# A change to a kernel

A Trainium2 kernel in raw Bass. Each change is traced through the code before it is run; then its result is given, and at the end why.

## The inputs

From the reference program:

~~~python
D_MODEL = 1024
BATCH = 1
SEQ = 1024
DEPTH = 1
N_META = 16
EPS = 1e-6
MLA_HEADS = 8
Q_LORA_RANK = 384
KV_LORA_RANK = 256
QK_NOPE_DIM = 128
QK_ROPE_DIM = 64
V_HEAD_DIM = 128
MLA_WIDTH = MLA_HEADS * V_HEAD_DIM
ROPE_THETA = 10000.0
Q_BLOCK = 128
HGRN_KEY_DIM = 128
HGRN_HEADS = D_MODEL // HGRN_KEY_DIM
HGRN_VAL_DIM = D_MODEL // HGRN_HEADS
HGRN_K_WIDTH = HGRN_HEADS * HGRN_KEY_DIM
HGRN_V_WIDTH = HGRN_HEADS * HGRN_VAL_DIM
CHUNK = 64
SUB_CHUNK = 16
N_SUB = CHUNK // SUB_CHUNK
HGRN_PAD = CHUNK - N_META
D_FF = -(-8 * D_MODEL // (3 * 256)) * 256
IN_SIZES = [Q_LORA_RANK, KV_LORA_RANK, QK_ROPE_DIM,
            HGRN_K_WIDTH, HGRN_K_WIDTH, HGRN_K_WIDTH, HGRN_V_WIDTH, HGRN_V_WIDTH,
            D_MODEL, D_MODEL]
IN_WIDTH = int(sum(IN_SIZES))
IN_SPLIT = [int(v) for v in np.cumsum(IN_SIZES)[:-1]]
kernel_name = "hybrid_mla_hgrn2_gated_encoder"
_drawn_inputs = setup_inputs
def setup_inputs(seed: int = 0) -> dict:
    key = jax.random.key(seed)
    ks = jax.random.split(key, 20)
    f32 = jnp.float32
    nrm = lambda k, shape, fan_in: jax.random.normal(k, shape, f32) * fan_in ** -0.5
    gain = lambda k, shape: 1.0 + 0.02 * jax.random.normal(k, shape, f32)
    return {
        "x": jax.random.normal(ks[0], (BATCH, SEQ, D_MODEL), f32),
        "meta_tokens": jax.random.normal(ks[1], (N_META, D_MODEL), f32),
        "g_mix_pre": gain(ks[2], (DEPTH, D_MODEL)),
        "w_in": nrm(ks[3], (DEPTH, D_MODEL, IN_WIDTH), D_MODEL),
        "g_cq": gain(ks[4], (DEPTH, Q_LORA_RANK)),
        "g_ckv": gain(ks[5], (DEPTH, KV_LORA_RANK)),
        "w_uq": nrm(ks[6], (DEPTH, Q_LORA_RANK, MLA_HEADS * (QK_NOPE_DIM + QK_ROPE_DIM)), Q_LORA_RANK),
        "w_ukv": nrm(ks[7], (DEPTH, KV_LORA_RANK, MLA_HEADS * (QK_NOPE_DIM + V_HEAD_DIM)), KV_LORA_RANK),
        "lb_logits": 0.1 * jax.random.normal(ks[8], (DEPTH + 1, 2, HGRN_K_WIDTH), f32),
        "g_hgrn": gain(ks[9], (DEPTH, HGRN_VAL_DIM)),
        "w_o": nrm(ks[10], (DEPTH, D_MODEL, D_MODEL), D_MODEL),
        "g_mix_post": gain(ks[11], (DEPTH, D_MODEL)),
        "g_ffn_pre": gain(ks[12], (DEPTH, D_MODEL)),
        "w_gate": nrm(ks[13], (DEPTH, D_MODEL, D_FF), D_MODEL),
        "w_up": nrm(ks[14], (DEPTH, D_MODEL, D_FF), D_MODEL),
        "w_down": nrm(ks[15], (DEPTH, D_FF, D_MODEL), D_FF),
        "g_ffn_post": gain(ks[16], (DEPTH, D_MODEL)),
    }
def setup_inputs(seed=0):
    import zlib
    import numpy as np
    out = dict(_drawn_inputs(seed))
    spreads = {}
    factors = {'meta_tokens': 2.798,
     'g_cq': 8.0,
     'g_ckv': 8.0,
     'lb_logits': 22.475,
     'g_hgrn': 25.128,
     'g_mix_post': 3.428,
     'g_ffn_pre': 3.474,
     'g_ffn_post': 17.473}
    for name, (base, spread) in spreads.items():
        noise = np.random.default_rng([zlib.crc32(name.encode()), seed]).standard_normal(out[name].shape)
        drawn = base * np.exp(spread * noise) if base else spread * noise
        out[name] = __import__('jax').numpy.asarray(drawn.astype(out[name].dtype))
    for name, factor in factors.items():
        out[name] = (out[name] * factor).astype(out[name].dtype)
    return out
~~~

## The kernel

This version passes the check below. Parts that the changes do not touch are left out, as marked.

~~~python
from contextlib import ExitStack
import numpy as np
import concourse.bass as bass
from concourse import mybir
F32 = mybir.dt.float32
F32R = mybir.dt.float32r
U32 = mybir.dt.uint32
ACT = mybir.ActivationFunctionType
ALU = mybir.AluOpType
AX = mybir.AxisListType
P = 128
D = 1024
SEQ = 1024
META = 16
L = SEQ + META
ROW = 64
LP = -(-L // ROW) * ROW
RAW = -(-6 * L // ROW) * ROW
EPS = 1e-6
KT = D // P
# ... lines 21 to 23 left out
SM_SCALE = (P + ROPE) ** -0.5
D_FF = 2816
FT = D_FF // P
CH = 128
NCH = SEQ // CH
SUB = 32
QUARTER = D // 4
HALF = 512
GC = HALF // CH
TT = SEQ // P
CHUNKS2 = [(0, HALF), (HALF, HALF)]
CHUNKS3 = [(0, 384), (384, 384), (768, 272)]
IN_HGRN = ["ff", "fb", "q", "hg", "gh", "ga"]
class At:
# ... lines 38 to 42 left out
    def index(self):
        return self.base if self.j is None else self.j * self.step + self.base
class Signal:
    def __init__(self, sem, per):
        self.sem, self.per = sem, per
    def wait(self, eng, at, k, lag=0):
# ... lines 49 to 52 left out
        eng.wait_ge(self.sem, n)
def three(pe, out, wh, wl, xh, xl, start, stop):
    pe.matmul(out, wh, xh, start=start, stop=False)
    pe.matmul(out, wh, xl, start=False, stop=False)
    return pe.matmul(out, wl, xh, start=False, stop=stop)
class Weights:
    def __init__(self, t, sb):
        self.raw, self.hi, self.lo = (sb(f"w_{n}", [P, 2 * KT * P], dt)
                                      for n, dt in (("raw", F32), ("hi", F32R), ("lo", F32R)))
        self.sem_in = [Signal(t.sem(f"w_in{i}"), 3 * 16) for i in range(2)]
        self.hi_done, self.lo_done = Signal(t.sem("w_hi_done"), 6), Signal(t.sem("w_lo_done"), 6)
    def of_part(self):
        return [x[:].rearrange("p (k m) -> p k m", k=KT) for x in (self.raw, self.hi, self.lo)]
    def of_blocks(self):
        return (*self.blocks(), self.sem_in, self.hi_done, self.lo_done)
    def blocks(self):
        return [[x[:, i * KT * P:(i + 1) * KT * P].rearrange("p (k m) -> p k m", k=KT) for i in range(2)]
                for x in (self.raw, self.hi, self.lo)]
    def halves_of_second(self):
        return [[x[:, KT * P + i * HALF:KT * P + (i + 1) * HALF] for i in range(2)]
                for x in (self.raw, self.hi, self.lo)]
def normalize_and_values(nc, t, hn_hi, hn_lo, weights):
    with ExitStack() as c:
# ... lines 76 to 83 stand in the diff
        block_raw, block_hi, block_lo, block_in, block_hi_done, block_lo_done = weights.of_blocks()
# ... lines 85 to 129 stand in the diff
                    sp.wait_ge(v_copied, n + 1)
# ... lines 131 to 138 stand in the diff
                    sp.wait_ge(v_out[i], 16 * (len(units) // 2))
# ... lines 140 to 182 stand in the diff
                act.wait_ge(lb_diff, 1)
# ... lines 184 to 206 stand in the diff
            @block.gpsimd
# ... lines 208 to 221 stand in the diff
                    pool.wait_ge(block_hi_done.sem, i + 1)
                    pool.tensor_tensor(block_lo[i], block_raw[i], block_hi[i].bitcast(F32), ALU.subtract
# ... lines 224 to 257 stand in the diff
    def __init__(self, chunks, banks):
        self.chunks, self.banks = chunks, banks
        self.after = [sum(len(x) for x in chunks[:s + 1]) for s in range(6)]
    def first(self, s):
        return self.after[s] - len(self.chunks[s])
    def part_of(self, e):
        return next(s for s in range(6) if e < self.after[s])
OF_HEAD = Projections([CHUNKS3 if n == "ff" else CHUNKS2 for n in IN_HGRN], [0, 1, 2, 3] + [0, 1, 2] * 3)
OF_LATENTS = Projections([CHUNKS2 if n == "cq" else CHUNKS3 for n, _ in LATENTS], [0, 1, 2] * 5)
N_PROJ = OF_HEAD.after[-1]
def projections(p):
    return OF_LATENTS if p.j is None and p.base == HEADS else OF_HEAD
PE_STEPS = [(36, "turn", 0), (38, "turn", 1), (39, "updates", 0), (40, "turn", 2), (42, "updates", 1),
            (43, "turn", 3), (45, "turn", 4), (47, "updates", 2), (51, "inside", 0), (53, "updates", 3),
            (57, "updates", 4), (60, "inside", 1), (66, "outputs", 0), (71, "inside", 2), (75, "norm_sum", 0),
            (78, "inside", 3), (85, "outputs", 1), (90, "norm_sum", 1)]
ACT_STEPS = [("weight", 1), ("sigmoids", 0), ("chunk", 0), ("chunk", 1), ("weight", 2), ("ends_exp", 0),
             ("chunk", 2), ("chunk", 3), ("ends_exp", 1), ("ends_copy", 0), ("ends_copy", 1), ("ends_copy", 2),
# ... lines 276 to 290 left out
def hgrn_heads(nc, t, hn_hi, hn_lo, weights):
    with ExitStack() as c:
        def sb(name, shape, dt=F32):
            return c.enter_context(nc.sbuf_tensor(name, shape, dt))
        w_raw, w_hi, w_lo, w_in, w_hi_done, w_lo_done = weights.of_blocks()
        raw = {n: t.raw[:, s * L:s * L + (L if n == "ff" else SEQ)] for s, n in enumerate(IN_HGRN)}
        cum, sub, key = ([sb(f"{n}_f", [P, LP])[:, 0:L], sb(f"{n}_b", [P, SEQ])[:]] for n in ("cum", "sub", "key"))
        q, gate = sb("q", [P, SEQ]), sb("gate", [P, SEQ])
        FACTORS = 6 * HALF
        factor = [sb("factor_f", [P, FACTORS]), sb("factor_b", [P, FACTORS])]
        ends = [factor[d][:, 0:L if d == FWD else SEQ] for d in (FWD, BWD)]
        ends_t = [sb(f"ends_t{d}", [P, NCH, P]) for d in (FWD, BWD)]
        ends_meta_t = sb("ends_meta_t", [META, P])
        state = [sb(f"state{d}", [P, NCH, P]) for d in (FWD, BWD)]
        scores, diagonal = sb("scores", [P, GC, P]), sb("diagonal", [P, GC, P])
        values = sb("values_h", [P, TT + 1, P])
        square = sb("o_square", [P, HALF])
        rs = square
# ... lines 309 to 311 left out
        scan_mask = sb("scan_mask", [P, L], mybir.dt.uint8)
        bank = [c.enter_context(nc.psum_tensor(f"h_bank{i}", [P, HALF], F32)) for i in range(8)]
        ends_bank, in_bank, o_bank, u_bank = bank[4:8]
# ... lines 315 to 330 left out
        def iterations(eng, both):
            both(At(0), None)
            both(At(1), At(0))
            with eng.Fori(0, HEADS - 2) as j:
# ... lines 335 to 343 left out
        def place(dd, name, g=0):
            a = {"q64": 0, "k64": 256, "q128": 512, "k128": 768, "q32": 1024, "k32": 1536, "q0": 2048 + g * HALF}[name]
            n = 256 if name in ("q64", "k64", "q128", "k128") else HALF
            return factor[dd][:, a:a + n]
        def in_time(dd, ap):
            return ap if dd == FWD else ap[:, ::-1]
        with nc.Block() as block:
            @block.sync
            def _(sp):
                def load(p, s):
                    w_hi_done.wait(sp, p, s - 1)
                    w_lo_done.wait(sp, p, s - 1)
                    sp.dma_start(w_raw[s % 2][:], dram_block(t.d["w_hgrn"], p.index() * 6 + s)
                                 ).then_inc(w_in[s % 2].sem, 16)
                def both(p, h):
                    for s in range(6):
                        if more(p, s + 1):
                            load(p, s + 1)
                        if h is not None and s == 1:
# ... lines 363 to 365 left out
                            hi = h.index()
                            sp.dma_start(values[:, 0:TT, :], t.d_v[:, 0:TT, bass.ts(hi, P)]).then_inc(v_in.sem, 16)
                            sp.dma_start(values[0:META, TT, :],
                                         t.d_v[0:META, TT, bass.ts(hi, P)]).then_inc(v_in.sem, 16)
                            sig_done.wait(sp, h, 6)
                            sp.dma_start(dram_head(t.d_ga, hi), raw["ga"][:]).then_inc(ga_out.sem, 16)
                        if h is not None and s == 5:
                            store_r(h, 0)
                def store_r(h, g, lag=0):
                    r_done.wait(sp, h, 2 * g + 2, lag)
                    sp.dma_start(dram_head(t.d_r, h.index() - lag)[:, g * HALF:(g + 1) * HALF],
# ... lines 377 to 389 left out
            def _(act):
                def sigmoids(h, _):
# ... lines 392 to 395 left out
                    for n in IN_HGRN:
                        dst = {"q": q, "hg": gate}.get(n, raw[n])
                        act.activation(dst[:], raw[n][:], ACT.Sigmoid).then_inc(sig_done.sem, 1)
                    act.preload_act_table_set("natural_log_exp_and_others")
                    for dd, n in ((FWD, "ff"), (BWD, "fb")):
                        sig_done.wait(act, h, dd + 1)
                        hh = h.index() + dd * HEADS
                        act.activation(sub[dd][:], raw[n][:], ACT.Ln, bias=t.lb[:, bass.ds(hh, 1)],
                                       scale=t.omlb[:, bass.ds(hh, 1)]).then_inc(g_done.sem, 1)
                def ends_act(h, dd):
                    ends_dif.wait(act, h, dd + 1)
                    edge = cum[dd][:, CH - 1:SEQ:CH] if dd == FWD else cum[dd][:, 0:SEQ:CH]
                    act.activation(decay[dd][:], edge, ACT.Exp).then_inc(ends_exp.sem, 1)
                    act.activation(ends[dd], ends[dd], ACT.Exp).then_inc(ends_exp.sem, 1)
                def ends_copy(h, i):
                    ends_turned.wait(act, h, i + 1)
                    if i == 0:
                        act.copy(ends_meta_t[:], ends_bank[0:META, 0:P]).then_inc(ends_copied.sem, 1)
                        return
                    dd, g = TURNS[i - 1]
                    act.copy(ends_t[dd][:, g * GC:(g + 1) * GC, :],
                             ends_bank[:].rearrange("p (u d) -> p u d", u=GC)).then_inc(ends_copied.sem, 1)
                def factors_act(h, i):
# ... lines 419 to 424 left out
                    act.activation(place(dd, "q0", g), cum[dd][:, lo:lo + HALF], ACT.Exp).then_inc(fac_exp.sem, 1)
                def norm_square(h, g):
# ... lines 427 to 431 left out
                    act.activation(square[:], o_bank[:], ACT.Square).then_inc(o_squared.sem, 1)
                def norm_rs(h, g):
                    o_summed.wait(act, h, g + 1)
                    act.activation(rs[:], u_bank[:], ACT.Ln, bias=t.gain("eps", 0),
                                   scale=1.0 / P).then_inc(rs_done.sem, 1)
                    rs_done.wait(act, h, 2 * g + 1)
                    act.activation(rs[:], rs[:], ACT.Exp, scale=-0.5).then_inc(rs_done.sem, 1)
                def weight_hi(p, s):
                    w_in[s % 2].wait(act, p, 16 * (s // 2 + 1))
                    proj_done.wait(act, p, projections(p).after[s - 2] if s >= 2 else 0)
                    act.copy(w_hi[s % 2][:], w_raw[s % 2][:]).then_inc(w_hi_done.sem, 1)
                def copy_chunk(p, h, e):
# ... lines 444 to 459 left out
                    act.copy(t.raw[:, s * L + a:s * L + a + w],
                             bank[made.banks[e]][:, 0:w]).then_inc(proj_copied.sem, 1)
# ... lines 462 to 476 left out
            def _(dve):
                def keys(h, dd):
                    sig_done.wait(dve, h, dd + 1)
                    hh = h.index() + dd * HEADS
                    dve.tensor_scalar(key[dd][:], raw["ff" if dd == FWD else "fb"][:], t.momlb[:, bass.ds(hh, 1)],
                                      t.omlb[:, bass.ds(hh, 1)], ALU.mult, ALU.add).then_inc(key_done.sem, 1)
                def queries(h, _):
                    sig_done.wait(dve, h, 3)
                    dve.tensor_tensor(q[:], q[:], raw["q"][:], ALU.mult).then_inc(q_done.sem, 1)
                def gates(h, _):
                    sig_done.wait(dve, h, 5)
                    dve.tensor_tensor(gate[:], gate[:], raw["hg"][:], ALU.mult).then_inc(gate_done.sem, 1)
                    gate_done.wait(dve, h, 1)
                    dve.scalar_tensor_tensor(out=gate[:], in0=gate[:], scalar=t.gain("hgrn", 0), in1=raw["gh"][:],
                                             op0=ALU.mult, op1=ALU.mult).then_inc(gate_done.sem, 1)
# ... lines 492 to 536 left out
                def factors_multiply(h, i):
# ... lines 538 to 541 left out
                    for span in (64, 128):
                        n = HALF // span
                        for name, src, second in ((f"q{span}", q, dd == FWD), (f"k{span}", key[dd], dd == BWD)):
                            dst = place(dd, name).rearrange("p (n l) -> p n l", n=n)
                            dve.tensor_tensor(dst, dst, spans(src, lo, n, span, second), ALU.mult)
                    for name, src in (("q0", q), ("q32", q), ("k32", key[dd])):
                        at = place(dd, name, g)
                        last = dve.tensor_tensor(at, at, src[:, lo:lo + HALF], ALU.mult)
# ... lines 550 to 571 left out
                def keep(h, i):
# ... lines 573 to 582 left out
                    src = in_bank[:].rearrange("p (u t) -> p u t", u=GC)
                    last = keep_where("mask_f" if dd == FWD else "mask_b", scores, src)
                    if dd == BWD:
                        last = keep_where("ident", diagonal, src)
# ... lines 587 to 605 left out
                def weight_lo(p, s):
                    w_hi_done.wait(dve, p, s + 1)
                    dve.tensor_tensor(w_lo[s % 2][:], w_raw[s % 2][:], w_hi[s % 2][:].bitcast(F32),
                                      ALU.subtract).then_inc(w_lo_done.sem, 1)
# ... lines 610 to 621 left out
            def _(pe):
                def turn(h, i):
# ... lines 624 to 632 left out
                    for u in range(GC):
                        a = (g * GC + u) * CH
                        last = pe.transpose(ends_bank[:, u * P:(u + 1) * P], ends[dd][:, a:a + CH],
                                            t.const("ident"))
                    last.then_inc(ends_turned.sem, 1)
                def updates(h, i):
# ... lines 639 to 647 left out
                    for u in range(GC):
                        ch = g * GC + u
                        last = pe.matmul(u_bank[:, u * P:(u + 1) * P], ends_t[dd][:, ch, :], values[:, ch, :],
                                         start=True, stop=True)
                    last.then_inc(u_done.sem, 1)
                def inside(h, i):
# ... lines 654 to 663 left out
                    for span in (128, 64):
                        half = span // 2
                        for n in range(HALF // span):
# ... lines 667 to 670 left out
                            last = pe.matmul(in_bank[keys:keys + half, queries:queries + half],
# ... lines 672 to 674 left out
                def outputs(h, g):
# ... lines 676 to 681 left out
                    for u in range(GC):
                        ch, a = g * GC + u, slice(u * CH, (u + 1) * CH)
                        pe.matmul(o_bank[:, a], values[:, ch, :], scores[:, u, :], start=True, stop=False)
                        for dd in (FWD, BWD):
                            last = pe.matmul(o_bank[:, a], state[dd][:, ch, :], place(dd, "q0", g)[:, a],
# ... lines 687 to 694 left out
                def project(p, h, s):
                    made = projections(p)
                    w_lo_done.wait(pe, p, s + 1)
                    for i, (a, w) in enumerate(made.chunks[s]):
# ... lines 699 to 706 left out
                        for k in range(KT):
                            last = three(pe, out, w_hi[s % 2][:, k, :], w_lo[s % 2][:, k, :], hn_hi[:, k, a:a + w],
# ... lines 709 to 728 left out
TAIL = HALF // 2
HEAD = L - TAIL
# ... lines 731 to 734 left out
class Latents:
    def __init__(self, t, weights, memory, semaphores):
        def sb(name, shape, dt=F32):
            return memory.enter_context(t.nc.sbuf_tensor(name, shape, dt))
# ... lines 739 to 750 left out
def latents(nc, t, lat):
    with ExitStack() as c:
        def sb(name, shape, dt=F32):
            return c.enter_context(nc.sbuf_tensor(name, shape, dt))
# ... lines 755 to 758 left out
        TILES = [("ckv", 0), ("ckv", 1), ("cq", 0), ("cq", 1), ("cq", 2)]
        width = {"ckv": L, "cq": SEQ, "kr": L}
        chunks = {"ckv": CHUNKS3, "cq": CHUNKS2}
        raw = {x: t.raw[:, s * L:s * L + width[x[0]]] for s, x in enumerate(LATENTS)}
        square = {x: sb(f"l_square_{x[0]}{x[1]}", [P, width[x[0]]]) for x in TILES}
        rs = {n: sb(f"rs_{n}", [P, width[n]]) for n in ("ckv", "cq")}
        hi, lo = ({n: lat.parts[n, x] for n in ("ckv", "cq")} for x in ("hi", "lo"))
        turned = sb("kr_turned", [P, L])
        stage = [sb(f"mv_stage{i}", [P, HALF]) for i in range(2)]
        bank = [c.enter_context(nc.psum_tensor(f"l_bank{i}", [P, HALF], F32)) for i in range(8)]
        sum_banks = {"cq": bank[3:5], "ckv": bank[5:8]}
        sem = t.sem
        w_in, table_in = [sem(f"lw_in{i}") for i in range(2)], sem("table_in")
        w_hi_done, w_lo_done = sem("lw_hi_done"), sem("lw_lo_done")
        squared = {x: sem(f"squared_{x[0]}{x[1]}") for x in TILES}
        summed = {n: sem(f"summed_{n}") for n in rs}
        rs_done = {n: sem(f"rs_done_{n}") for n in rs}
        scaled, hi_done, lo_done = ([{n: sem(f"{e}_{n}") for n in width} for e in ("scaled", "hi_done", "lo_done")])
        turned_done, folded, padded = sem("kr_turned_done"), sem("kr_folded"), sem("latents_padded")
        v_done, v_copied = sem("mv_done"), sem("mv_copied")
        v_out = [sem(f"mv_out{i}") for i in range(2)]
        units = [(half, tile) for half in range(2) for tile in range(TT + 1)]
# ... lines 781 to 898 left out
def attention_heads(nc, t, weights, lat, used):
    with ExitStack() as c:
        def sb(name, shape, dt=F32):
            return c.enter_context(nc.sbuf_tensor(name, shape, dt))
# ... lines 903 to 913 left out
        TILES, QS = TT + 1, HALF // P
# ... lines 915 to 928 left out
        s_bank = [c.enter_context(nc.psum_tensor(f"a_scores{i}", [P, 2 * HALF], F32)) for i in range(2)]
        bank = [c.enter_context(nc.psum_tensor(f"a_bank{i}", [P, HALF], F32)) for i in range(4)]
        tail_bank, turn_bank, o_bank = bank[0], bank[1:3], bank[3]
        first, second = s_bank[0][:, 0:HALF], s_bank[0][:, HALF:2 * HALF]
        PIECES = [("k", 2 * QT, KVT, ckv, a, w, out) for (a, w), out in zip(KEYS, (first, second, tail_bank[:]))]
# ... lines 934 to 1012 left out
                    pool.tensor_tensor(v["lo", par][:], v_raw, v["hi", par][:].bitcast(F32), ALU.subtract
                                       ).then_inc(v_lo_done.sem, 1)
# ... lines 1015 to 1040 left out
                        act.copy(k_nope["hi", par][:, key_at(a, w)], src[:, 0:w]).then_inc(piece_hi.sem, 1)
# ... lines 1042 to 1045 left out
                    act.copy(q_nope["hi", half][:], src).then_inc(piece_hi.sem, 1)
                def fold_high(p, half):
                    fold_done.wait(act, p, half + 1)
                    act.copy(q_rope["hi", half][:], o_bank[:]).then_inc(fold_hi.sem, 1)
# ... lines 1050 to 1053 left out
                    act.copy(v["hi", par][:], v_raw).then_inc(v_hi_done.sem, 1)
# ... lines 1055 to 1113 left out
                        dve.tensor_tensor(k_nope["lo", par][:, key_at(a, w)], src[:, 0:w],
                                          k_nope["hi", par][:, key_at(a, w)].bitcast(F32),
                                          ALU.subtract).then_inc(piece_read.sem, 1)
# ... lines 1117 to 1119 left out
                        dve.tensor_tensor(q_nope["lo", half][:], src, q_nope["hi", half][:].bitcast(F32),
                                          ALU.subtract).then_inc(piece_read.sem, 1)
# ... lines 1122 to 1128 left out
                    dve.tensor_tensor(q_rope["lo", half][0:ROPE, :], o_bank[0:ROPE, :],
                                      q_rope["hi", half][0:ROPE, :].bitcast(F32), ALU.subtract
                                      ).then_inc(fold_lo.sem, 1)
# ... lines 1132 to 1168 left out
                    dve.tensor_tensor(lat.mixed_parts["lo"][:, k, :], lat.mixed_first[:, k, :],
                                      lat.mixed_parts["hi"][:, k, :].bitcast(F32), ALU.subtract).then_inc(first_lo, 1)
# ... lines 1171 to 1321 left out
def output_and_ffn(nc, t, weights, mixed_first, mixed_out):
    with ExitStack() as c:
        def sb(name, shape, dt=F32):
            return c.enter_context(nc.sbuf_tensor(name, shape, dt))
# ... lines 1326 to 1330 left out
        ffn_in = {(0, "hi"): sb("ffn_in0_hi", [P, KT, HALF], F32R)}
        w_raw, w_hi, w_lo = weights.blocks()
        square = [sb(f"f_square{i}", [P, HALF]) for i in range(2)]
        rs, silu = sb("f_rs", [P, HALF]), sb("silu", [P, HALF])
# ... lines 1335 to 1347 left out
        bank = [c.enter_context(nc.psum_tensor(f"f_bank{i}", [P, HALF], F32)) for i in range(8)]
        gate_bank, up_bank, y_bank, sum_bank, rs_bank = bank[4], bank[5], bank[6:8], bank[2], bank[0]
# ... lines 1350 to 1353 left out
        MP_ = KT // 2
# ... lines 1355 to 1359 left out
        sem = t.sem
        w_in = [sem(f"fw_in{i}") for i in range(2)]
        w_hi_done, w_lo_done = sem("fw_hi_done"), sem("fw_lo_done")
        OUT_BLOCKS = 2 * KT
        FFN_BLOCKS = 2 * FT + 3 * KT
# ... lines 1365 to 1367 left out
            sem(f"out_{n}") for n in ("done", "copied", "squared", "added", "summed", "rs"))
# ... lines 1369 to 1378 left out
        zeroed, summed, rs_done = sem("sum_zeroed"), sem("f_summed"), sem("f_rs_done")
        f_scaled, out_added, stored = sem("f_scaled"), sem("result_added"), sem("result_stored")
        h2_in = [sem(f"h2_in{i}") for i in range(2)]
        MP = KT // 2
# ... lines 1383 to 1451 left out
                def load_x(s, first, n):
                    sp.dma_start(x_res[:, first:first + n, :], t.d["x"][:, first:first + n, s * HALF:(s + 1) * HALF]
                                 ).then_inc(x_in, 16)
# ... lines 1455 to 1509 left out
                def weight_lo(count, i):
                    pool.wait_ge(w_hi_done, count)
                    pool.tensor_tensor(w_lo[i][:], w_raw[i][:], w_hi[i][:].bitcast(F32),
                                       ALU.subtract).then_inc(w_lo_done, 1)
# ... lines 1514 to 1559 left out
                def inverse_rms(s):
                    act.wait_ge(summed, s + 1)
                    if s:
                        act.wait_ge(f_scaled, s * KT)
                    else:
                        act.wait_ge(o_scaled, 2 * KT)
                    act.activation(rs_bank[:], sum_bank[:], ACT.Ln, bias=t.gain("eps", 0), scale=1.0 / D
                                   ).then_inc(rs_done, 1)
                    act.wait_ge(rs_done, 2 * s + 1)
                    act.activation(rs_bank[:], rs_bank[:], ACT.Exp, scale=-0.5).then_inc(rs_done, 1)
# ... lines 1570 to 1599 left out
                def normed_hi(m):
                    act.wait_ge(n_done, m + 1)
                    act.copy(acts[0]["hi"][:, m, :], normed[m % 2]).then_inc(n_hi, 1)
# ... lines 1603 to 1669 left out
                        dve.tensor_tensor(hidden["lo"][:, f, :], prod[:].unsqueeze(1),
                                          hidden["hi"][:, f, :].bitcast(F32), ALU.subtract
                                          ).then_inc(hid_lo.sem, 1)
# ... lines 1673 to 1705 left out
                    dve.tensor_tensor(acts[s]["lo"][:, m, :], normed[i].unsqueeze(1),
                                      acts[s]["hi"][:, m, :].bitcast(F32), ALU.subtract).then_inc(n_lo, 1)
# ... lines 1708 to 1799 left out
                        ins = three(pe, out[:], w_hi[slot][:, k, :], w_lo[slot][:, k, :], x["hi"][:, tile[k], :],
                                    x["lo"][:, tile[k], :], first and k == 0, last and k == n - 1)
# ... lines 1802 to 1871 left out
    def sem(self, name):
        handle = self.sems.enter_context(self.nc.semaphore(name))
        self.taken.append(handle)
        return handle
    def gain(self, name, k):
        a = GAINS[name] + k
        return self.gains[:, a:a + 1]
    def const(self, name):
        i = [n for n, _ in CONSTS].index(name)
        return self.consts[:, i * P:(i + 1) * P]
# ... lines 1882 to 1887 left out
N_GAINS = _at
# ... lines 1889 to 1900 left out
def bass_hybrid_encoder_layer(nc, d, out):
    with ExitStack() as ctx:
# ... lines 1903 to 1907 left out
        t.d_mixed = nc.dram_tensor("mixed", (HEADS, P, HALF), F32, kind="Internal").ap()
        t.d_h2 = nc.dram_tensor("h2", (P, KT, SEQ), F32, kind="Internal").ap()
# ... lines 1910 to 1913 left out
        t.gains = ctx.enter_context(nc.sbuf_tensor("gains", [P, N_GAINS], F32))
        t.lb = ctx.enter_context(nc.sbuf_tensor("lb", [P, 2 * HEADS], F32))
        t.omlb = ctx.enter_context(nc.sbuf_tensor("one_minus_lb", [P, 2 * HEADS], F32))
# ... lines 1917 to 1919 left out
        with nc.sbuf_tensor("raw", [P, RAW], F32) as raw:
            t.raw = raw
            with nc.sbuf_tensor("hn_hi", [P, KT, LP], F32R) as hi, nc.sbuf_tensor("hn_lo", [P, KT, LP], F32R) as lo:
# ... lines 1923 to 1942 left out
    at = np.cumsum([0, Q_RANK, KV_RANK, ROPE] + [D] * 7)
# ... lines 1944 to 1971 left out
        np.full((P, 1), EPS, np.float32)], axis=1)
# ... lines 1973 to 1985 left out
~~~

## The check

Each version is built for the chip and then run in the instruction-level simulator with its race detector on. The run must end, and the outputs must be finite and agree with the reference within bounds. A version can fail by a data race, a semaphore race, a deadlock, NaN or inf, wrong values, a read of memory that it has not written, or a refusal by the build. The simulator fills memory that was never written with NaN and refuses most reads of bytes that still belong to an earlier tile. The race detector takes semaphore waits and drains, with what follows from them, as order. Queue order serves between TensorE's matmuls and transposes, except in the row-tile case below; on another engine it does not order a compute instruction's write after an earlier compute instruction's read, whatever the distance. It also counts as data races, when nothing orders them, two engines on one PSUM bank and 32-partition quadrant, reads included; two matmuls from different row tiles of one tiling mode into one bank and quadrant; and two Pool instructions in which different Q7 cores both read or both write the same 16 partitions, the cores being counted from each operand's start partition. A wait on an engine's compute instruction covers its earlier compute instructions. Most reads of SBUF or PSUM bytes last written under another tensor's name are refused, padding included.

## Change 1, to the kernel above

~~~diff
--- before.py
+++ after.py
@@ -76,8 +76,8 @@
         def sb(name, shape, dt=F32):
             return c.enter_context(nc.sbuf_tensor(name, shape, dt))
         X = sb("X", [P, KT, L])
-        square = [t.raw[:, i * L:(i + 1) * L] for i in range(2)]
-        square_sum, rs = t.raw[:, 2 * L:3 * L], t.raw[:, 3 * L:4 * L]
+        square = [t.raw[:, i * L:(i + 1) * L] for i in range(4)]
+        square_sum, rs = t.raw[:, 4 * L:5 * L], t.raw[:, 5 * L:6 * L]
         first_slot = weights.of_part()
         vw_raw, vw_hi, vw_lo = ([first_slot[i], sb(f"vw_{n}", [P, KT, QUARTER], dt)[:]]
                                 for i, (n, dt) in enumerate((("raw", F32), ("hi", F32R), ("lo", F32R))))
@@ -85,45 +85,56 @@
         stage = [sb(f"v_stage{i}", [P, QUARTER]) for i in range(2)]
         meta_hi, meta_lo = sb("meta_hi", [P, KT, P], F32R), sb("meta_lo", [P, KT, P], F32R)
         logits = sb("logits", [P, 2, 2 * HEADS])
+        UNITS = TT + 1
+        token_rs = sb("token_rs", [P, 2 * UNITS])
         BANKS = 7
         bank = [c.enter_context(nc.psum_tensor(f"n_bank{i}", [P, HALF], F32)) for i in range(BANKS)]
+        sum_bank = c.enter_context(nc.psum_tensor("n_sums", [P, HALF], F32))
         sem = t.sem
-        consts_in, lb_in = sem("consts_in"), sem("lb_in")
+        gains_in, consts_in, lb_in = sem("gains_in"), sem("consts_in"), sem("lb_in")
         x_in = [sem(f"x_in{k}") for k in range(KT)]
         vw_in = [sem(f"vw_in{i}") for i in range(2)]
-        squared, added, summed, rs_ready = sem("squared"), sem("added"), sem("summed"), sem("rs_ready")
-        scaled, hi_done, padded = sem("scaled"), sem("hn_hi_done"), sem("hn_padded")
-        lo_done = {"dve": sem("hn_lo_by_dve"), "pool": sem("hn_lo_by_pool")}
+        x_hi, x_lo, squared, added = sem("x_hi_done"), sem("x_lo_done"), sem("squared"), sem("added")
+        token_summed, token_rs_done = sem("token_summed"), sem("token_rs_done")
+        summed, rs_ready, gained = sem("summed"), sem("rs_ready"), sem("x_gained")
+        scaled, hn_hi_done, hn_lo_done, padded = sem("scaled"), sem("hn_hi_done"), sem("hn_lo_done"), sem("hn_padded")
         lb_diff, lb_sig = sem("lb_diff"), sem("lb_sig")
         vw_hi_done, vw_lo_done = sem("vw_hi_done"), sem("vw_lo_done")
         v_done, v_copied = sem("v_done"), sem("v_copied")
         v_out = [sem(f"v_out{i}") for i in range(2)]
-        units = [(part, tile) for part in range(4) for tile in range(TT + 1)]
-        LO_BY_POOL = [3, 5, 7]
-        LO_BY_DVE = [k for k in range(KT) if k not in LO_BY_POOL]
-        def wait_lo(eng, k):
-            if k in LO_BY_POOL:
-                eng.wait_ge(lo_done["pool"], LO_BY_POOL.index(k) + 1)
-            else:
-                eng.wait_ge(lo_done["dve"], LO_BY_DVE.index(k) + 1)
-        def make_lo(eng, k):
-            by = "pool" if k in LO_BY_POOL else "dve"
-            eng.wait_ge(scaled, k + 1)
-            eng.wait_ge(hi_done, k + 1)
-            eng.tensor_tensor(hn_lo[:, k, :], X[:, k, :], hn_hi[:, k, :].bitcast(F32), ALU.subtract
-                              ).then_inc(lo_done[by], 1)
+        units = [(part, tile) for part in range(4) for tile in range(UNITS)]
+        PIECE = [slice(i * KT // 2, (i + 1) * KT // 2) for i in range(2)]
+        def pieces(part):
+            return 2 if part == 0 else part + 2
+        def tokens(tile):
+            return slice(tile * P, min((tile + 1) * P, L))
+        def place(n):
+            if n < BANKS:
+                return bank[n][:, 0:QUARTER]
+            if n < UNITS:
+                return bank[n - 2][:, QUARTER:2 * QUARTER]
+            return bank[(n - UNITS) % BANKS][:, 0:QUARTER]
         with nc.Block() as block:
             @block.sync
             def _(sp):
-                for k in range(KT):
+                def load_x(k):
                     sp.dma_start(X[:, k, :], t.d["x"][:, k, :]).then_inc(x_in[k], 16)
+                def load_first(i):
+                    sp.dma_start(vw_raw[0][:, PIECE[i], :], t.d["vw"][0][:, PIECE[i], :]).then_inc(vw_in[0], 16)
+                sp.dma_start(t.gains[:], t.d["gains"]).then_inc(gains_in, 16)
+                load_x(0)
+                load_first(0)
+                load_x(1)
+                load_x(2)
+                load_first(1)
+                for k in range(3, KT):
+                    load_x(k)
                 sp.dma_start(t.consts[:], t.d["consts"]).then_inc(consts_in, 16)
-                sp.dma_start(t.gains[:], t.d["gains"]).then_inc(consts_in, 16)
                 sp.dma_start(logits[:], t.d["logits"]).then_inc(lb_in, 16)
-                for part in range(4):
+                for part in range(1, 4):
                     if part >= 2:
-                        sp.wait_ge(vw_hi_done, part - 1)
-                        sp.wait_ge(vw_lo_done, part - 1)
+                        sp.wait_ge(vw_hi_done, pieces(part - 2))
+                        sp.wait_ge(vw_lo_done, pieces(part - 2))
                     sp.dma_start(vw_raw[part % 2], t.d["vw"][part]).then_inc(vw_in[part % 2], 16)
                 for n, (part, tile) in enumerate(units):
                     rows = P if tile < TT else META
@@ -131,8 +142,8 @@
                     sp.dma_start(t.d_v[0:rows, tile, part * QUARTER:(part + 1) * QUARTER],
                                  stage[n % 2][0:rows, :]).then_inc(v_out[n % 2], 16)
                     if (part, tile) == (2, TT):
-                        sp.wait_ge(vw_hi_done, 3)
-                        sp.wait_ge(vw_lo_done, 3)
+                        sp.wait_ge(vw_hi_done, pieces(2))
+                        sp.wait_ge(vw_lo_done, pieces(2))
                         for i in range(2):
                             sp.dma_start(block_raw[i], t.d["w_hgrn"][i]).then_inc(block_in[i].sem, 16)
                 for i in range(2):
@@ -140,43 +151,86 @@
             @block.scalar
             def _(act):
                 act.preload_act_table_set("natural_log_exp_and_others")
-                for k in range(KT):
+                def hi(k):
                     act.wait_ge(x_in[k], 16)
-                    if k >= 2:
-                        act.wait_ge(added, max(k - 2, 1))
-                    act.activation(square[k % 2], X[:, k, :], ACT.Square).then_inc(squared, 1)
+                    act.activation(hn_hi[:, k, :], X[:, k, :], ACT.Copy, scale=t.gain("mix_pre", k)).then_inc(x_hi, 1)
+                def square_of(k):
+                    if k >= 4:
+                        act.wait_ge(added, max(k - 4, 1))
+                    act.activation(square[k % 4], X[:, k, :], ACT.Square).then_inc(squared, 1)
+                def split_first(i):
+                    act.wait_ge(vw_in[0], 16 * (i + 1))
+                    act.copy(vw_hi[0][:, PIECE[i], :], vw_raw[0][:, PIECE[i], :]).then_inc(vw_hi_done, 1)
                 def split(part):
-                    act.wait_ge(vw_in[part % 2], 16 * (part // 2 + 1))
+                    act.wait_ge(vw_in[part % 2], 48 if part == 2 else 16 * (part // 2 + 1))
                     if part >= 2:
-                        act.wait_ge(v_done, (TT + 1) * (part - 1))
+                        act.wait_ge(v_done, UNITS * (part - 1))
                     act.copy(vw_hi[part % 2], vw_raw[part % 2]).then_inc(vw_hi_done, 1)
-                act.wait_ge(consts_in, 32)
-                act.wait_ge(summed, 1)
-                for i, (a, n) in enumerate(CHUNKS3):
-                    act.activation(rs[:, a:a + n], bank[i][:, 0:n], ACT.Ln, bias=t.gain("eps", 0),
-                                   scale=1.0 / D).then_inc(rs_ready, 1)
-                act.wait_ge(rs_ready, 3)
-                act.activation(rs, rs, ACT.Exp, scale=-0.5).then_inc(rs_ready, 1)
-                split(0)
-                for k in range(KT):
-                    act.wait_ge(scaled, k + 1)
-                    act.copy(hn_hi[:, k, :], X[:, k, :]).then_inc(hi_done, 1)
-                split(1)
-                for k in range(KT):
-                    wait_lo(act, k)
-                act.wait_ge(hi_done, KT)
-                act.copy(meta_hi[:, :, 0:META], hn_hi[:, :, SEQ:L].bitcast(F32)).then_inc(padded, 1)
-                act.copy(meta_lo[:, :, 0:META], hn_lo[:, :, SEQ:L].bitcast(F32)).then_inc(padded, 1)
-                for n, (part, tile) in enumerate(units):
+                def inverse_rms(dst, src, before, done, first):
+                    act.wait_ge(*before)
+                    act.activation(dst, src, ACT.Ln, bias=t.gain("eps", 0)[0:dst.shape[0], :], scale=1.0 / D
+                                   ).then_inc(done, 1)
+                    act.wait_ge(done, first + 1)
+                    act.activation(dst, dst, ACT.Exp, scale=-0.5).then_inc(done, 1)
+                def evict(n):
+                    part, tile = units[n]
                     rows = P if tile < TT else META
-                    act.wait_ge(v_done, n + 1)
+                    act.wait_ge(v_done, n + 3 if BANKS - 2 <= n < BANKS else n + 1)
                     if n >= 2:
                         act.wait_ge(v_out[n % 2], 16 * (n // 2))
-                    act.copy(stage[n % 2][0:rows, :], bank[(3 + n) % BANKS][0:rows, 0:QUARTER]).then_inc(v_copied, 1)
+                    if part < 2:
+                        act.activation(stage[n % 2][0:rows, :], place(n)[0:rows, :], ACT.Copy,
+                                       scale=token_rs[0:rows, 2 * tile:2 * tile + 1]).then_inc(v_copied, 1)
+                    else:
+                        act.copy(stage[n % 2][0:rows, :], place(n)[0:rows, :]).then_inc(v_copied, 1)
+                def pad():
+                    act.copy(meta_hi[:, :, 0:META], hn_hi[:, :, SEQ:L].bitcast(F32)).then_inc(padded, 1)
+                    act.copy(meta_lo[:, :, 0:META], hn_lo[:, :, SEQ:L].bitcast(F32)).then_inc(padded, 1)
+                def normed_hi(tile):
+                    act.wait_ge(scaled, tile + 1)
+                    act.copy(hn_hi[:, :, tokens(tile)], X[:, :, tokens(tile)]).then_inc(hn_hi_done, 1)
+                act.wait_ge(gains_in, 16)
+                hi(0)
+                split_first(0)
+                hi(1)
+                square_of(0)
+                hi(2)
+                split_first(1)
+                square_of(1)
+                for k in range(3, KT):
+                    hi(k)
+                    square_of(k - 1)
+                square_of(KT - 1)
+                split(1)
+                act.wait_ge(x_hi, KT)
+                act.wait_ge(x_lo, KT)
+                pad()
+                inverse_rms(token_rs[:, 0:2 * TT], sum_bank[:, 0:2 * TT], (token_summed, 1), token_rs_done, 0)
+                inverse_rms(token_rs[0:META, 2 * TT:2 * UNITS], sum_bank[0:META, 2 * TT:2 * UNITS], (token_summed, 1),
+                            token_rs_done, 2)
+                act.wait_ge(token_rs_done, 4)
+                for n, (part, tile) in enumerate(units):
+                    evict(n)
+                    if n < KT:
+                        act.activation(X[:, n, :], X[:, n, :], ACT.Copy, scale=t.gain("mix_pre", n)).then_inc(gained, 1)
                     if tile == TT and part < 2:
                         split(part + 2)
+                    if UNITS <= n < UNITS + 3:
+                        a, w = CHUNKS3[n - UNITS]
+                        act.wait_ge(summed, n - UNITS + 1)
+                        act.activation(rs[:, a:a + w], sum_bank[:, 0:w], ACT.Ln, bias=t.gain("eps", 0),
+                                       scale=1.0 / D).then_inc(rs_ready, 1)
+                        if n == UNITS + 2:
+                            act.wait_ge(rs_ready, 3)
+                            act.activation(rs, rs, ACT.Exp, scale=-0.5).then_inc(rs_ready, 1)
+                    if UNITS + 3 <= n < 2 * UNITS + 3:
+                        normed_hi(n - UNITS - 3)
+                    if n == 2 * UNITS + 4:
+                        act.wait_ge(hn_lo_done, UNITS)
+                        act.wait_ge(hn_hi_done, UNITS)
+                        pad()
                     if (part, tile) == (3, 2):
-                        act.wait_ge(v_done, (TT + 1) * 3)
+                        act.wait_ge(v_done, UNITS * 3)
                         for i in range(2):
                             act.wait_ge(block_in[i].sem, 16)
                             act.copy(block_hi[i], block_raw[i]).then_inc(block_hi_done.sem, 1)
@@ -184,23 +238,45 @@
                 act.activation(t.lb[:], logits[:, 0, :], ACT.Sigmoid).then_inc(lb_sig, 1)
             @block.vector
             def _(dve):
-                for k in range(1, KT):
+                def lo(k):
+                    dve.wait_ge(x_hi, k + 1)
+                    dve.scalar_tensor_tensor(out=hn_lo[:, k, :], in0=X[:, k, :], scalar=t.gain("mix_pre", k),
+                                             in1=hn_hi[:, k, :].bitcast(F32), op0=ALU.mult, op1=ALU.subtract
+                                             ).then_inc(x_lo, 1)
+                def add(k):
                     dve.wait_ge(squared, k + 1)
                     if k > 1:
                         dve.wait_ge(added, k - 1)
-                    dve.tensor_tensor(square_sum, square[0] if k == 1 else square_sum, square[k % 2],
+                    dve.tensor_tensor(square_sum, square[0] if k == 1 else square_sum, square[k % 4],
                                       ALU.add).then_inc(added, 1)
+                def weight_lo_first(i):
+                    dve.wait_ge(vw_hi_done, i + 1)
+                    dve.tensor_tensor(vw_lo[0][:, PIECE[i], :], vw_raw[0][:, PIECE[i], :],
+                                      vw_hi[0][:, PIECE[i], :].bitcast(F32), ALU.subtract).then_inc(vw_lo_done, 1)
+                lo(0)
+                weight_lo_first(0)
+                lo(1)
+                lo(2)
+                weight_lo_first(1)
+                for k in range(3, KT):
+                    add(k - 2)
+                    lo(k)
+                add(KT - 2)
+                add(KT - 1)
                 dve.wait_ge(lb_in, 16)
                 dve.tensor_tensor(logits[:, 0, :], logits[:, 0, :], logits[:, 1, :],
                                   ALU.subtract).then_inc(lb_diff, 1)
                 dve.wait_ge(rs_ready, 4)
-                dve.wait_ge(consts_in, 32)
-                for k in range(KT + 1):
-                    if k < KT:
-                        dve.scalar_tensor_tensor(out=X[:, k, :], in0=X[:, k, :], scalar=t.gain("mix_pre", k),
-                                                 in1=rs, op0=ALU.mult, op1=ALU.mult).then_inc(scaled, 1)
-                    if k and k - 1 in LO_BY_DVE:
-                        make_lo(dve, k - 1)
+                dve.wait_ge(gained, KT)
+                for tile in range(UNITS):
+                    at = tokens(tile)
+                    dve.wait_ge(v_done, UNITS + tile + 1)
+                    dve.tensor_tensor(X[:, :, at], X[:, :, at],
+                                      rs[:, at].unsqueeze(1).to_broadcast([P, KT, at.stop - at.start]), ALU.mult
+                                      ).then_inc(scaled, 1)
+                    dve.wait_ge(hn_hi_done, tile + 1)
+                    dve.tensor_tensor(hn_lo[:, :, at], X[:, :, at], hn_hi[:, :, at].bitcast(F32), ALU.subtract
+                                      ).then_inc(hn_lo_done, 1)
                 dve.wait_ge(lb_sig, 1)
                 dve.tensor_scalar(t.omlb[:], t.lb[:], -1.0, 1.0, ALU.mult, ALU.add)
                 dve.tensor_scalar(t.momlb[:], t.lb[:], 1.0, -1.0, ALU.mult, ALU.add)
@@ -208,14 +284,12 @@
             def _(pool):
                 def weight_lo(part):
                     i = part % 2
-                    pool.wait_ge(vw_hi_done, part + 1)
+                    pool.wait_ge(vw_hi_done, pieces(part))
                     pool.tensor_tensor(vw_lo[i], vw_raw[i], vw_hi[i].bitcast(F32), ALU.subtract
                                        ).then_inc(vw_lo_done, 1)
                 pool.memset(meta_hi[:, :, META:].bitcast(F32), 0.0).then_inc(padded, 1)
                 pool.memset(meta_lo[:, :, META:].bitcast(F32), 0.0).then_inc(padded, 1)
-                weight_lo(0)
-                for k in LO_BY_POOL:
-                    make_lo(pool, k)
+                pool.wait_ge(added, KT - 1)
                 for part in range(1, 4):
                     weight_lo(part)
                 for i in range(2):
@@ -224,34 +298,57 @@
                                        ).then_inc(block_lo_done.sem, 1)
             @block.tensor
             def _(pe):
-                pe.wait_ge(consts_in, 32)
-                pe.wait_ge(added, KT - 1)
-                for i, (a, n) in enumerate(CHUNKS3):
-                    last = pe.matmul(bank[i][:, 0:n], t.const("ones"), square_sum[:, a:a + n], start=True, stop=True)
-                last.then_inc(summed, 1)
                 def step(n, k):
                     part, tile = units[n]
-                    cols = slice(tile * P, (tile + 1) * P)
-                    x_hi = hn_hi[:, k, cols] if tile < TT else meta_hi[:, k, :]
-                    x_lo = hn_lo[:, k, cols] if tile < TT else meta_lo[:, k, :]
-                    return three(pe, bank[(3 + n) % BANKS][:, 0:QUARTER], x_hi, x_lo, vw_hi[part % 2][:, k, :],
+                    left = {x: of[:, k, tokens(tile)] if tile < TT else meta[:, k, :]
+                            for x, of, meta in (("hi", hn_hi, meta_hi), ("lo", hn_lo, meta_lo))}
+                    return three(pe, place(n), left["hi"], left["lo"], vw_hi[part % 2][:, k, :],
                                  vw_lo[part % 2][:, k, :], k == 0, k == KT - 1)
-                pe.wait_ge(vw_lo_done, 1)
-                pe.wait_ge(rs_ready, 3)
+                def token_sums():
+                    pe.wait_ge(consts_in, 16)
+                    pe.wait_ge(added, KT - 1)
+                    for tile in range(UNITS):
+                        rows = P if tile < TT else META
+                        last = pe.matmul(sum_bank[0:rows, 2 * tile:2 * tile + 2], square_sum[:, tokens(tile)],
+                                         t.const("ones")[:, 0:2], start=True, stop=True)
+                    last.then_inc(token_summed, 1)
+                def row_sum(i):
+                    a, w = CHUNKS3[i]
+                    if i:
+                        pe.wait_ge(rs_ready, i)
+                    else:
+                        pe.wait_ge(token_rs_done, 4)
+                    pe.matmul(sum_bank[:, 0:w], t.const("ones"), square_sum[:, a:a + w], start=True, stop=True
+                              ).then_inc(summed, 1)
                 for k in range(KT):
-                    wait_lo(pe, k)
+                    pe.wait_ge(x_lo, k + 1)
+                    pe.wait_ge(vw_lo_done, k // (KT // 2) + 1)
                     for n in range(BANKS):
                         last = step(n, k)
                         if k == KT - 1:
                             last.then_inc(v_done, 1)
-                pe.wait_ge(padded, 4)
                 for n in range(BANKS, len(units)):
-                    if units[n][1] == 0:
-                        pe.wait_ge(vw_lo_done, units[n][0] + 1)
-                    pe.wait_ge(v_copied, n + 1 - BANKS)
+                    part, tile = units[n]
+                    if n == TT:
+                        token_sums()
+                        pe.wait_ge(padded, 4)
+                    if tile == 0:
+                        pe.wait_ge(vw_lo_done, pieces(part))
+                    if part == 2:
+                        pe.wait_ge(hn_lo_done, tile + 1)
+                    if (part, tile) == (2, TT):
+                        pe.wait_ge(padded, 6)
+                    if n >= UNITS + BANKS:
+                        pe.wait_ge(v_copied, n + 1 - BANKS)
+                    elif n >= UNITS + BANKS - 2:
+                        pe.wait_ge(v_copied, n - BANKS + 1)
+                    elif n >= UNITS:
+                        pe.wait_ge(v_copied, n - UNITS + 1)
                     for k in range(KT):
                         last = step(n, k)
                     last.then_inc(v_done, 1)
+                    if UNITS <= n < UNITS + 3:
+                        row_sum(n - UNITS)
 FWD, BWD = 0, 1
 LATENTS = [("ckv", 0), ("cq", 0), ("cq", 1), ("cq", 2), ("ckv", 1), ("kr", 0)]
 class Projections:
~~~

### Trace

1. Hunks in order.
 - Setup: four square buffers; `square_sum`, `rs` move to `t.raw[:, 4L:6L]`. New `token_rs` [128, 18], `sum_bank`, semaphores, `pieces`, `tokens`, `place`.
 - SP: gains on `gains_in`; the first value weight comes in two DMAs from `load_first`, both on `vw_in[0]`; later waits use `pieces`.
 - ACT: gain and high split on raw X, squares, `split_first`, `inverse_rms`, evictions scaled per token for parts 0 and 1, X multiplied by gain in place, `normed_hi` per tile, a second `pad`.
 - DVE: `lo`, `add`, `weight_lo_first`, per-tile scaling.
 - Pool: starts at part 1.
 - PE: `token_sums`, `row_sum`, seven k-outer groups on raw X, new bank waits.

2. Space. 6L = 6240 and RAW = 98·64 = 6272, so `rs` ends inside `raw`. Seven banks plus `n_sums` make eight PSUM banks. `token_rs` adds 72 bytes per partition. No pressure arises.

3. SP loads. The queue issues gains, `load_x(0)`, `load_first(0)`, `load_x(1)`, `load_x(2)`, `load_first(1)` with no wait among them. Each `load_first` does `.then_inc(vw_in[0], 16)`. ACT then does `act.wait_ge(vw_in[0], 16 * (i + 1))`: 16 before copying `PIECE[0]`, 32 before `PIECE[1]`. Can something other than the first DMA meet the wait for 16? Both DMAs may be in flight, since nothing on SP holds the second until the first has landed or until ACT has passed its wait. The Trainium skill (DMA: Bandwidth & Descriptors) states that completion is not FIFO per issuing engine, and that two in-flight DMAs sharing one semaphore let early engine completions of the later one fill the count of the earlier. So the value 16 can be a mixture, or in the extreme come from the second DMA alone.

4. Could an earlier ACT wait close it? Before `split_first(0)` ACT waits on `gains_in` and `x_in[0]`, neither of which follows `load_first(0)` completing. The other printed users in this function keep the other pattern: `x_in[k]` has one DMA each, the old code waited on `consts_in` for its full 32, `v_out[i]` alternates with an ACT wait before the next store, and part 2's load on `vw_in[0]` sits behind `sp.wait_ge(vw_hi_done, 2)`. That third DMA is ordered: it is issued after both copies, and the wait for 48 needs all three. The wait for 32 is also full. Only the wait for 16 is left open. If it passes early, ACT reads `vw_raw[0][:, PIECE[0], :]` while the DMA still writes it, and DVE's `weight_lo_first(0)` inherits the gap through `vw_hi_done`.

5. Squares. `square_of(4)` overwrites `square[0]` after `added >= 1` (read by `add(1)`); `square_of(5)` likewise; `square_of(6)` needs 2, `square_of(7)` needs 3. DVE issues `add(k-2)` before `lo(k)`; ACT at k=7 needs two adds for `square_of(6)`, and `add(2)` needs `squared` 3, already issued. No cycle forms.

6. Value banks. Units 0..6 take the left halves of banks 0..6; unit 7 takes bank 5 right, unit 8 bank 6 right. Does ACT read bank 5 while PE writes unit 7? `evict(5)` waits `v_done` 8 and `evict(6)` 9, so not. Unit 9 (bank 0) waits `v_copied` 1, unit 13 (bank 4) 5, unit 14 (bank 5) 8, unit 15 (bank 6) 9, unit 16 (bank 0) 10. Each covers the bank's last reader. The start of unit 7 clears bits of a finished group only.

7. `sum_bank`. `token_sums` writes columns 0..17, the last pair on 16 rows; ACT reads exactly those. `row_sum(0)` waits `token_rs_done` 4, `row_sum(1)` and `(2)` wait `rs_ready` 1 and 2. ACT at n=9 waits `summed` 1, issued by PE after unit 9. Order holds, and the wait chain advances.

8. X and the parts. ACT's in-place gain follows `x_lo` 8 for the DVE reads, `x_hi` 8 for its own `hi` reads, and `token_summed` → `added` 7 → `squared` 8 for its square reads. DVE scaling waits `gained` 8 and `v_done` 10+tile, so PE has finished both raw reads of that tile. `normed_hi(0)` runs at n=12, `normed_hi(8)` at n=20; unit 18 needs `hn_lo_done` 1 from n=12. At n=22 the second `pad` follows `v_done` 23, past the last use of the raw meta tiles in unit 17; unit 26 waits `padded` 6. `padded` 4 is the full count of two Pool and two ACT increments before that, and the next two come only after PE has moved on.

9. Weight counts. `vw_hi_done` goes 1, 2 (pieces), 3, 4, 5, matching `pieces` 2, 3, 4, 5. Pool's part 1 waits 3, and part 2 waits 4, which ACT signals after `v_done` 9. PE's first loop waits `k // 4 + 1`. These close. Scale operands are [P, 1] fp32 pointers, legal on ACT.

10. Weighing. The bank reuse, the accumulations and the in-place updates are each closed by a counted wait. The one open place is `vw_in[0]`: two unordered DMAs and a wait for the first 16. It exists on every schedule as a wait that different increments can meet, at the start of the kernel, and precedes any data race on the weight piece that follows from it. The forecast is a semaphore race; the remaining doubt is whether the detector treats DMAs of one queue as raising the semaphore in order.

Verdict before the run: it fails with a semaphore race (chance of passing: 17 in 100).

### Result

The version failed with a semaphore race.

~~~text
SemaphoreRace: Activation (I-157) waits for semaphore $115 vw_in0 >= 16, which can be met by SP (I-54) (incremented it to 16) and also by SP (I-57) (incremented it to 32): on hardware the wait may pass after either.
~~~

## Trying a fix

Steps 3 and 4 found this fault: semaphore $115 `vw_in0` is `vw_in[0]`, I-157 is ACT's wait for 16 in `split_first(0)`, and SP's I-54 and I-57 are the two `load_first` DMAs. Each piece needs its own semaphore, so that 16 means that whole piece.

~~~diff
--- before.py
+++ after.py
@@ -95,4 +95,5 @@
         x_in = [sem(f"x_in{k}") for k in range(KT)]
         vw_in = [sem(f"vw_in{i}") for i in range(2)]
+        first_in = [vw_in[0], sem("vw_first_in1")]
         x_hi, x_lo, squared, added = sem("x_hi_done"), sem("x_lo_done"), sem("squared"), sem("added")
         token_summed, token_rs_done = sem("token_summed"), sem("token_rs_done")
@@ -121,5 +122,5 @@
                     sp.dma_start(X[:, k, :], t.d["x"][:, k, :]).then_inc(x_in[k], 16)
                 def load_first(i):
-                    sp.dma_start(vw_raw[0][:, PIECE[i], :], t.d["vw"][0][:, PIECE[i], :]).then_inc(vw_in[0], 16)
+                    sp.dma_start(vw_raw[0][:, PIECE[i], :], t.d["vw"][0][:, PIECE[i], :]).then_inc(first_in[i], 16)
                 sp.dma_start(t.gains[:], t.d["gains"]).then_inc(gains_in, 16)
                 load_x(0)
@@ -160,8 +161,8 @@
                     act.activation(square[k % 4], X[:, k, :], ACT.Square).then_inc(squared, 1)
                 def split_first(i):
-                    act.wait_ge(vw_in[0], 16 * (i + 1))
+                    act.wait_ge(first_in[i], 16)
                     act.copy(vw_hi[0][:, PIECE[i], :], vw_raw[0][:, PIECE[i], :]).then_inc(vw_hi_done, 1)
                 def split(part):
-                    act.wait_ge(vw_in[part % 2], 48 if part == 2 else 16 * (part // 2 + 1))
+                    act.wait_ge(vw_in[part % 2], 16 * (part // 2 + 1))
                     if part >= 2:
                         act.wait_ge(v_done, UNITS * (part - 1))
~~~

Each wait for 16 now has one DMA that can meet it. Part 2 raises `vw_in[0]` to 32, and SP issues it only after `vw_hi_done` 2, behind both ACT waits; its own wait is now 32, not 48. The patch takes one more semaphore, against a total that rests on left-out lines. A second fault hidden by the first remains possible, but the bank, padding and scaling counts recounted in the trace close, so passing is likely. Chance of passing: 82 in 100.

The patched version passed the check.

The run confirms that the race is gone, that the recounted wait for 32 holds, that the extra semaphore fits, and that no second fault shows in the check; the patched version was not run on a chip. The patch cures the fault: each piece has its own count, no wait is added on SP, and both `load_first` DMAs can still overlap. It gives up one semaphore and no part of the change.

## Why change 1 failed

A wait for part of what is in flight on one semaphore does not tell which DMA landed; the message and step 3's skill page agree. Before the change one DMA brought part 0, and part 2's load on `vw_in[0]` stood behind `vw_hi_done`, so 16 meant the whole part. By that page a chip could be harmed: ACT could copy `PIECE[0]` before all of it landed and take in bytes that are not yet the weights; not run.

The trace in hindsight. The forecast was right. Step 3 decided it: the value 16 on `vw_in[0]` "can be a mixture" of the two DMAs. Step 4 closed the escape by showing that no earlier ACT wait covers `load_first(0)`. The result settles the closing doubt whether the detector treats DMAs of one queue as raising the semaphore in order: for these two DMAs it does not. Steps 5 to 9, which found the other counts closed, agree with the pass of the patched version.

To carry over. When several DMAs raise one semaphore, as after one load is split, check each wait that does not count them all. It is safe if each DMA that it does not count is ordered after the wait or after the completion of the DMAs that it counts; otherwise the wait alone does not identify which DMA landed.
